# A change to a kernel

A Trainium2 kernel in Tile. Each change is traced through the code before it is run; then its result is given, and at the end why.

## The inputs

From the reference program:

~~~python
D_MODEL = 2048
BATCH = 1
SEQ = 256
DEPTH = 1
CTX_LEN = 256
GRID_W = 64
HEAD_DIM = 64
N_Q_HEADS = D_MODEL // (2 * HEAD_DIM)
N_KV_HEADS = N_Q_HEADS // 4
ATTN_WIDTH = N_Q_HEADS * HEAD_DIM
KV_WIDTH = N_KV_HEADS * HEAD_DIM
POOL_WINDOWS = (2, 4, 8, 16)
POOL_GROUPS = len(POOL_WINDOWS)
POOL_WIDTH = D_MODEL - ATTN_WIDTH
POOL_GROUP_DIM = POOL_WIDTH // POOL_GROUPS
MIX_WIDTH = ATTN_WIDTH + POOL_WIDTH
IN_WIDTH = ATTN_WIDTH + 2 * KV_WIDTH + POOL_WIDTH
D_FF = 4 * D_MODEL
WINDOW = 128
BLOCK = 128
ROPE_BASE = 10000.0
N_MOD = 6
EPS = 1e-6
NEG_INF = -1e30
HEAD_DIM_2 = 128
N_HEADS = 4
BRANCH_WIDTH = N_HEADS * HEAD_DIM_2
N_BRANCHES = 4
DIFF_DIM = HEAD_DIM_2 // 2
IDX_HEADS = 16
IDX_DIM = 64
TOPK_MAX = 256
DILATED_CONFIGS = ((128, 1), (512, 4), (2048, 16))
N_BUCKETS = 32
MAX_DISTANCE = 2048
BLOCK_Q = 128
RMS_EPS = 1e-6
N_BIAS_HEADS = 3 * N_HEADS
QKV_COLS = 3 * BRANCH_WIDTH
IN_OFFSETS = tuple(int(o) for o in np.cumsum(IN_SIZES)[:-1])
def setup_inputs(seed=0):
    out = dict(first_inputs(seed))
    for name, value in second_inputs(seed + 1).items():
        if name != "x":
            out[name + "_2"] = value
    return out
def setup_inputs(seed=0):
    import zlib
    import numpy as np
    out = dict(_drawn_inputs(seed))
    spreads = {}
    factors = {'ctx': 2.785,
     'norm_attn_w': 8.0,
     'norm_mlp_w': 4.705,
     'attn_sink': 8.0,
     'diff_lq1_2': 200.0,
     'diff_lk1_2': 6.645,
     'diff_lq2_2': 45.368,
     'diff_lk2_2': 14.811,
     'diff_subln_w_2': 4.587}
    for name, (base, spread) in spreads.items():
        noise = np.random.default_rng([zlib.crc32(name.encode()), seed]).standard_normal(out[name].shape)
        drawn = base * np.exp(spread * noise) if base else spread * noise
        out[name] = jnp.asarray(drawn.astype(out[name].dtype))
    for name, factor in factors.items():
        out[name] = (out[name] * factor).astype(out[name].dtype)
    return out
~~~

## The kernel

This version passes the check below. Parts that the changes do not touch are left out, as marked.

~~~python
from collections import deque
from contextlib import ExitStack
import concourse.bass as bass
import concourse.tile as tile
from concourse import mybir
from concourse._compat import with_exitstack
FP32 = mybir.dt.float32
F32R = mybir.dt.float32r
AF = mybir.ActivationFunctionType
OP = mybir.AluOpType
AX = mybir.AxisListType
PSUM = bass.MemoryType.PSUM
DRAM = bass.MemoryType.DRAM
D = 2048
T = 256
EPS = 1e-6
NEG = -1e30
# ... lines 18 to 24 stand in the diff
C1_COS, C1_SIN, C1_SEL, C1_N = 0, 128, 256, 258
C2_TRI, C2_CNT, C2_CAUSAL, C2_SCORE, C2_N = 0, 256, 512, 768, 1024
Z0, GATE0, DSA0, IDXQ0, IDXK0, FOX0, FOXF0, DIFF0, DIL0 = 0, 2048, 10240, 11776, 12800, 12880, 14416, 14420, 15956
@with_exitstack
def two_blocks_kernel(ctx: ExitStack, tc: tile.TileContext, I, out: bass.AP):
    nc = tc.nc
    ctx.enter_context(tc.manual_schedule())
    V, S, G, PE = nc.vector, nc.scalar, nc.gpsimd, nc.tensor
    const = ctx.enter_context(tc.tile_pool(name="const", bufs=1))
    raw_p = ctx.enter_context(tc.tile_pool(name="raw", bufs=RAW))
    w_p = ctx.enter_context(tc.tile_pool(name="w", bufs=5))
    xr = ctx.enter_context(tc.tile_pool(name="xr", bufs=8))
    nat = ctx.enter_context(tc.tile_pool(name="nat", bufs=1))
    dram = ctx.enter_context(tc.tile_pool(name="scratch", bufs=1, space=DRAM))
    ps_p = ctx.enter_context(tc.tile_pool(name="ps", bufs=1, space=PSUM))
    banks = {"acc": 4, "ada": 1, "b": 3}
    def bank(shape, name="bk", tag="b"):
        return ps_p.tile(shape, FP32, tag=tag, name=name, bufs=banks[tag])
    def xtile(tag, dt=F32R, shape=(128, 4, 256)):
        return xr.tile(list(shape), dt, tag=tag, name="x" + tag)
    def act(out_, in_, func=AF.Copy, **kw):
        S.activation(out=out_, in_=in_, func=func, **kw)
    def sub_lo(lo, full, hi):
        V.tensor_tensor(out=lo, in0=full, in1=hi.bitcast(FP32), op=OP.subtract)
    def bc(ap, shape):
        return ap.to_broadcast(shape)
    hp, lp, cq = deque(), deque(), deque()
    ctx_on = [False]
    def step(q):
        while q:
            try:
                next(q[0])
                return True
            except StopIteration:
                q.popleft()
        return False
    lp_rate, due = [1.0], [0.0]
    def beside(w):
        due[0] += w
        while due[0] >= 1:
            due[0] -= 1
            step(lp)
    def tick():
        if not step(hp) and ctx_on[0]:
            step(cq)
        beside(lp_rate[0])
    def drain(q):
        while step(q):
# ... lines 73 to 75 left out
    AHEAD = 3
    extra = dict(pool=None, until=0, live=0, main=0)
    from_extra, with_issue = set(), {}
    w_units, wtiles = [], {}
    accs = {}
    after_item, g_part = {}, []
# ... lines 82 to 93 left out
    def issue():
# ... lines 95 to 97 left out
        if items[i][1] is None:
# ... lines 99 to 112 left out
        if i in with_issue:
            with_issue.pop(i)()
        if it[0] == "w":
            _, parts, kt, n = it
            v = r[:, 0:kt * n].rearrange("p (k n) -> p k n", k=kt)
            for src, c0, c1 in parts:
                nc.sync.dma_start(v[:, :, c0:c1], src.rearrange("(k p) n -> p k n", p=128))
# ... lines 120 to 126 left out
    def prep():
# ... lines 128 to 132 left out
        while i not in raws:
            issue()
        r = raws[i]
        if it[0] == "w":
            _, parts, kt, n = it
            kh = kt // 2
            wh = w_p.tile([128, kh, n], F32R, tag="wh", name="wh")
            wl = w_p.tile([128, kh, n], F32R, tag="wl", name="wl")
            src = r[h] if parts is None else r[:, h * kh:(h + 1) * kh, :]
            act(wh, src)
            sub_lo(wl, src, wh)
            wtiles[i, h] = (wh, wl)
            state["uw"] += 1
            done = h == 1
        elif it[0] == "av":
            _, key, k, _ = it
            rf = r.rearrange("p k n -> p (k n)")
            c = cst[:, k, 0:1]
            if not g_part:
                g_part.append(extra["pool"].tile([128, 2048], FP32, tag="raw", name="g_part", bufs=RAW_EXTRA))
                V.tensor_scalar(g_part[0], rf, c, None, op0=OP.mult)
            else:
                for h_ in range(2):
                    s_ = slice(1024 * h_, 1024 * h_ + 1024)
                    V.scalar_tensor_tensor(out=g_part[0][:, s_], in0=rf[:, s_], scalar=c, in1=g_part[0][:, s_],
                                           op0=OP.mult, op1=OP.add)
            done = True
        else:
            kind, key, k, _ = it
            n_k = 4 if kind == "ak" else FILL if key == ("g", 5) else 16
            n = r.shape[2]
            if k == 0:
                accs[key] = bank([128, n], "adab", "ada")
            for j in range(4):
# ... lines 167 to 173 stand in the diff
        if done:
            raws.pop(i)
            if it[1] is None:
                return
            extra["live" if i in from_extra else "main"] -= 1
            issue()
# ... lines 180 to 182 left out
    def ahead(n=AHEAD):
        while n and state["uw"] < min(w_used[0] + AHEAD, len(w_units)) and not (
                state["hold"] is not None and state["up"] >= state["hold"] and next_kind() != "w"):
            prep()
            n -= 1
    def take(i, h, n=AHEAD):
        w_used[0] += 1
        while (i, h) not in wtiles:
            prep()
        ahead(n)
        return wtiles.pop((i, h))
    def mm3(acc, xs, wh, wl, first, last):
        hi, lo = xs
        PE.matmul(out=acc, lhsT=hi, rhs=wh, start=first, stop=False)
        PE.matmul(out=acc, lhsT=hi, rhs=wl, start=False, stop=False)
        PE.matmul(out=acc, lhsT=lo, rhs=wh, start=False, stop=last)
    def use_item(i, k0, klast, pairs, ticks=True):
        kt = items[i][2]
        kh = kt // 2
        for h in range(2):
            wh, wl = take(i, h)
            for j in range(kh):
                k = k0 + h * kh + j
                for acc, lhs in pairs:
                    mm3(acc, lhs(k), wh[:, j], wl[:, j], k == 0, k == klast)
            if ticks:
                tick()
    def new_acc(n=512):
        return bank([128, n], "acc", "acc")
    def block(idx, lhs, n=512):
        a = [new_acc(n) for _ in range(2)]
# ... lines 214 to 220 left out
    def pair(order, lhs, before=None):
        acc = [[new_acc() for _ in range(2)] for _ in range(2)]
        n = max(g for _, g, _ in order)
        for e, g, i in order:
            if before:
                before(g)
            use_item(i, 4 * g, 4 * n + 3, [(acc[e][t], (lambda k, t=t: lhs(k, t))) for t in range(2)])
        return acc
# ... lines 229 to 233 left out
    def w_block(w, r0, c0, kts=16, n=512):
        return [add_w("w", [(w[r0 + 512 * g:r0 + 512 * (g + 1), c0:c0 + n], 0, n)], 4, n) for g in range(kts // 4)]
    w_ada, w_in, w_out = I["w_ada"][0], I["w_in"][0], I["w_out"][0]
    w_up, w_down = I["w_mlp_up"][0], I["w_mlp_down"][0]
    w_in2, w_out2 = I["w_in_2"][0], I["w_out_2"][0]
    w_br = I["w_branch_2"][0]
    COLS = {"q0": 0, "q1": 512, "kv": 1024, "u0": 1536, "u1": 2048}
    win_blk = {}
    GROUPS = ((0, 2), (2, 2), (4, 4), (8, 4), (12, 4))
    LAST = len(GROUPS) - 1
    def ada_k(chunk, g, k):
        k0, n = GROUPS[g]
        c = chunk * D + k0 * 128
        add_direct("ak", ("col", chunk, g), k, w_ada[512 * k:512 * (k + 1), c:c + n * 128])
    ada_q, KINDS = deque(), []
    for key, chunk in (("g", 2), ("mod", 4), ("mod", 3)):
        for k in range(16):
            ada_q.append(((key, chunk), k, w_ada[128 * k:128 * (k + 1), chunk * D:(chunk + 1) * D]))
    def ada_n(n):
        for _ in range(n):
            if ada_q:
                add_direct(KINDS.pop(0) if KINDS else "an", *ada_q.popleft())
# ... lines 256 to 259 left out
    IN_ORDER = (("q0", "q1", "u0", "u1", "kv"),) * LAST + (("kv", "u0", "u1", "q0", "q1"),)
    for g, (k0, n) in enumerate(GROUPS):
        nxt = [(c, g + 1, k) for c in range(2) for k in range(4)] if g < LAST else []
        for nm in IN_ORDER[g]:
            win_blk[nm, g] = add_w("w", [(w_in[128 * k0:128 * (k0 + n), COLS[nm]:COLS[nm] + 512], 0, 512)], n, 512)
            for _ in range(2):
                if nxt:
                    ada_k(*nxt.pop(0))
                elif g == LAST and len(ada_q) > 48 - ADA_IN:
                    ada_n(1)
    wo_blk = {}
    def add_wo(n, g):
        wo_blk[n, g] = add_w("w", [(w_out[512 * g:512 * (g + 1), 512 * n:512 * n + 512], 0, 512)], 4, 512)
    for n in range(4):
        for g in (2, 3):
            add_wo(n, g)
            ada_n(ADA_POOL)
    for n in (0, 2):
        for g in (0, 1):
            for e in (0, 1):
                add_wo(n + e, g)
                ada_n(ADA_REST)
    assert not ada_q
    up_blk, down_blk, fill_unit = {}, {}, []
    for k in range(16):
        ada_q.append((("g", 5), k, w_ada[128 * k:128 * (k + 1), 5 * D:6 * D]))
    KINDS.extend(["an"] * FILL + ["av"] * (16 - FILL))
# ... lines 287 to 291 left out
    for c in range(4):
        for n in range(4):
            up_blk[c, n] = []
            for e, g in BOTH if c + n == 0 else [] if c == 0 and n == 1 else [(0, g) for g in range(4)]:
                up_blk[c, n].append((e, g, wtile(w_up, 512 * g, c * 2048 + (n + e) * 512)))
                if c:
                    count[0] += 1
                    ada_n(count[0] % 2)
                elif n + g + e == 0:
                    fill_unit.append(len(units))
                    ada_n(FILL)
        for n in range(4):
            down_blk[c, n] = [wtile(w_down, c * 2048 + 512 * g, n * 512) for g in range(4)]
    assert not ada_q
    def pair_w(w, r0, c0, c1, order):
        return [(e, g, wtile(w, r0 + 512 * g, (c0, c1)[e])) for e, g in order]
    in2 = {}
    for nm, c0, nb in (("dsa", DSA0, 3), ("sm", 0, 0), ("idx", IDXQ0, 2), ("fox", FOX0, 3), ("diff", DIFF0, 3),
                       ("dil", DIL0, 3), ("z", Z0, 4)):
        if nm == "sm":
            in2["sm"] = [add_w("w", None, 16, 84)]
        else:
            if nm == "dsa":
                in2["dsa", 0] = pair_w(w_in2, 0, c0, c0 + 512, LATE)
            for j in range(2 if nm == "dsa" else 0, nb):
                in2[nm, j] = w_block(w_in2, 0, c0 + 512 * j)
    br_blk = {}
    for n in range(4):
        for b in range(4):
            in2["gate", b, n] = w_block(w_in2, 0, GATE0 + b * D + n * 512)
            br_blk[b, n] = [add_w("w", [(w_br[b, :, n * 512:(n + 1) * 512], 0, 512)], 4, 512)]
    wo2_blk = [pair_w(w_out2, 0, 0, 512, LATE), *(w_block(w_out2, 0, 512 * n) for n in (2, 3))]
    narrow = []
    def ahead_of(i):
        return narrow
    ident = const.tile([128, 128], FP32, name="ident")
# ... lines 328 to 336 stand in the diff
    extra.update(pool=b1, until=up_blk[1, 0][0][2])
    for _ in range(2):
        issue()
    xn = nat.tile([128, 2, D], FP32, tag="n1", name="xn")
    cn = nat.tile([128, 2, D], FP32, tag="n2", name="cn")
    def load_x(t):
        def f():
            nc.sync.dma_start(xn[:, t], I["x"][0, t * 128:(t + 1) * 128, :])
        return f
    def load_ctx(t):
        def f():
            nc.sync.dma_start(cn[:, t], I["ctx"][0, t * 128:(t + 1) * 128, :])
        return f
# ... lines 350 to 360 stand in the diff
    with_issue[win_blk["u0", 0]] = load_ctx(1)
    for _ in range(RAW + RAW_EXTRA - 2):
        issue()
    sink = b1.tile([128, 8, 2, 2], FP32, name="sink", bufs=1)
    a = I["attn_sink"]
    sink1 = b1.tile([128, 16], FP32, name="sink1", bufs=1)
    G.dma_start(sink1, bass.AP(tensor=a.tensor, offset=a.offset, ap=[[0, 128], [1, 16]]))
    gb = {}
    def gate_bias(chunk):
        gb[chunk] = b1.tile([128, 512], FP32, tag="gb", name="gb", bufs=1)
        G.memset(gb[chunk], 0.0)
        a = I["b_ada"]
        for n in range(4):
            G.dma_start(gb[chunk][32 * n:32 * n + 1, :], bass.AP(tensor=a.tensor, offset=a.offset + chunk * D + n * 512,
# ... lines 375 to 390 stand in the diff
    bt = const.tile([128, 96], FP32, name="bt")
    naw, nmw, fnw, nw2, psc = (vt[:, a:b] for a, b in ((0, 16), (16, 32), (32, 48), (48, 64), (64, 72)))
    fnw2c = const.tile([128, 16], FP32, name="fnw2c")
    def vectors():
        bk = bank([128, 4, 128])
        PE.transpose(bk[:, 0, 0:72], vrows, ident[0:72, 0:72])
        PE.transpose(bk[:, 1, 0:96], brows, ident[0:96, 0:96])
        V.tensor_copy(out=vt, in_=bk[:, 0, 0:72])
        V.tensor_copy(out=bt, in_=bk[:, 1, 0:96])
        V.tensor_tensor(out=fnw2c, in0=fnw, in1=nw2, op=OP.mult)
    gate_bias(2)
    identr = b1.tile([128, 128], F32R, name="identr", bufs=1)
    V.tensor_copy(out=identr, in_=ident)
    maskr = b1.tile([128, 2, 128], F32R, name="maskr", bufs=1)
    mask = b1.tile([128, 2, 128], FP32, tag="p", name="mask")
    G.dma_start(mask, I["mask"])
    V.tensor_copy(out=maskr, in_=mask)
    sink8 = b1.tile([128, 8, 2, 2], FP32, name="sink8", bufs=1)
    V.tensor_copy(out=sink, in_=bc(sink1.rearrange("p (a e) -> p a e", e=2)[:, :, None, :], [128, 8, 2, 2]))
    V.tensor_scalar(sink8, sink, 8.0, None, op0=OP.mult)
    def rstd_of(ss, n, name, width=D):
        r = const.tile([128, n], FP32, tag="rstd", name=name, bufs=6)
        V.tensor_scalar(r, ss, 1.0 / width, EPS, op0=OP.mult, op1=OP.add)
        G.tensor_tensor(out=r, in0=r, in1=half_neg[:, 0:n], op=OP.pow)
        return r
    def squares(x2d, ss_col, pool, j=None):
        if j is None:
            j = pool.tile([128, 512], FP32, tag="rm", name="junk")
        act(j, x2d, AF.Square, accum_out=ss_col)
    ss0 = const.tile([128, 4, 4], FP32, name="ss0")
    sum0 = const.tile([128, 4], FP32, name="sum0")
    def first_norm(src, t, i):
        for q in range(4):
            squares(src[:, t, q * 512:(q + 1) * 512], ss0[:, i, q:q + 1], b1)
        V.tensor_reduce(out=sum0[:, i:i + 1], in_=ss0[:, i], axis=AX.X, op=OP.add)
# ... lines 426 to 433 left out
    sh_col = const.tile([128, 16, 2], FP32, name="sh_col")
    sc_col = const.tile([128, 16, 2], FP32, name="sc_col")
    shm_col = const.tile([128, 16], FP32, name="shm_col")
    scm_col = const.tile([128, 16], FP32, name="scm_col")
# ... lines 438 to 440 left out
        V.scalar_tensor_tensor(out=lo, in0=src, scalar=sc, in1=hi.bitcast(FP32), op0=OP.mult, op1=OP.subtract)
    def affine(src, hi, lo, pr, k0, sc, sh):
        v = b1.tile([128, 2, 256], FP32, tag="v", name="v")
        for j in range(2):
            k = k0 + 2 * pr + j
# ... lines 446 to 448 left out
    cq.append(ctx_norm())
    def first_cols(rows, chunk, g):
        if chunk == 0:
            colbs[g] = bank([128, 2, 4, 2], "colb")
        hp.append(first_cols_post(rows, chunk, g, colbs[g]))
        if chunk == 1:
            hp.append(h_group(g, 0))
            cq.append(h_group(g, 1))
    def first_cols_post(rows, chunk, g, colb):
        k0, n = GROUPS[g]
        for m in range(n):
            PE.matmul(out=colb[:, chunk, m, :], lhsT=rows[:, m * 128:(m + 1) * 128], rhs=c1[:, C1_SEL:C1_SEL + 2],
                      start=True, stop=True)
        s = slice(k0, k0 + n)
        b = bc(bt[:, 16 * chunk + k0:16 * chunk + k0 + n, None], [128, n, 2])
        if chunk == 0:
            V.tensor_tensor(out=sh_col[:, s], in0=colb[:, 0, 0:n], in1=b, op=OP.add)
        else:
            V.tensor_tensor(out=sc_col[:, s], in0=colb[:, 1, 0:n], in1=b, op=OP.add)
            V.scalar_tensor_tensor(out=sc_col[:, s], in0=sc_col[:, s], scalar=1.0,
                                   in1=bc(naw[:, s, None], [128, n, 2]), op0=OP.add, op1=OP.mult)
        yield
    def mod_cols(rows, chunk):
        bk = bank([128, 4, 4], "colr")
        for m in range(4):
            PE.matmul(out=bk[:, m, :], lhsT=rows[:, m * 128:(m + 1) * 128], rhs=ident[:, 0:128:32], start=True, stop=True)
        dst = shm_col if chunk == 3 else scm_col
        V.tensor_tensor(out=dst.rearrange("p (j m) -> p m j", j=4), in0=bk,
                        in1=bt[:, 16 * chunk:16 * chunk + 16].rearrange("p (j m) -> p m j", j=4), op=OP.add)
        if chunk == 4:
# ... lines 479 to 491 stand in the diff
        k0, n = GROUPS[g]
        hi, lo = xtile(tag), xtile(tag)
        for pr in range(n // 2):
            bk = bank([128, 2, 256])
            for j in range(2):
                k = k0 + 2 * pr + j
                for t in range(2):
                    PE.transpose(bk[:, j, t * 128:(t + 1) * 128], src[:, t, k * 128:(k + 1) * 128], ident)
            affine(bk, hi, lo, pr, k0, sc_col[:, :, w], sh_col[:, :, w])
            dst += [(hi[:, 2 * pr + j], lo[:, 2 * pr + j]) for j in range(2)]
            yield
    proj = {}
    def emit_until(i):
        while units[state["up"]][0] < i:
            prep()
    def in_block(nm, g, more=False):
        i = win_blk[nm, g]
# ... lines 509 to 522 stand in the diff
                        k = h * n // 2 + j
                        hi, lo = w[k0 + k]
                        mm3(a[2 * iw + t], (hi[:, s], lo[:, s]), wh[:, j], wl[:, j], k == 0, k == n - 1)
                        if more:
                            tick()
                    tick()
        for (nm_, t), ac in zip(keys, a):
            if nm_ not in proj:
                proj[nm_] = xtile("R" if nm_ in ("kv", "kvc") else "X", FP32, (128, 2, 512))
# ... lines 532 to 537 left out
    drain(hp)
    emit_until(win_blk["q0", 0])
    for _ in range(2):
        prep()
    while len(hx) < 2:
        step(hp)
    for g in range(LAST):
        for nm in IN_ORDER[g]:
            if g == 0 and nm == CTX_AT:
                ctx_on[0] = True
            in_block(nm, g)
    cos = [c1[:, C1_COS + 64 * t:C1_COS + 64 * (t + 1)] for t in range(2)]
    sin = [c1[:, C1_SIN + 64 * t:C1_SIN + 64 * (t + 1)] for t in range(2)]
    def rope(ps, nh, t, tag):
        m = b1.tile([128, 512], FP32, tag="rm", name="rm")[:, 0:nh * 64]
# ... lines 553 to 555 left out
        for b in range(2):
            V.tensor_tensor(out=m5[:, :, :, b, :], in0=p5[:, :, :, 1 - b, :],
                            in1=bc(s4[:, None, :, b, :], [128, nh, 2, 16]), op=OP.mult)
        yield
        V.tensor_tensor(out=p3, in0=p3, in1=bc(cos[t][:, None, :], [128, nh, 64]), op=OP.mult)
        yield
        for a in range(nh // 4):
            r = b1.tile([128, 4, 2, 64], FP32, tag=tag, name="dup")
            hs = slice(4 * a, 4 * a + 4)
            V.tensor_tensor(out=r, in0=bc(p3[:, hs, None, :], [128, 4, 2, 64]), in1=bc(m3[:, hs, None, :], [128, 4, 2, 64]),
# ... lines 566 to 568 left out
    for t in range(2):
        G.dma_start(x1[:, t], I["x"][0, t * 128:(t + 1) * 128, :])
    KH, KL = [], []
    QS = []
    def dup_t(dst, src):
        PE.transpose(dst, src.rearrange("p b d -> p (b d)"), ident)
    def k_post(j):
# ... lines 576 to 578 left out
        else:
            kr = b1.tile([128, 4, 2, 64], FP32, tag="p", name="dup")
            V.tensor_copy(out=kr, in_=bc(proj["kvc"][:, j - 2, 0:256].rearrange("p (h d) -> p h d", h=4)[:, :, None, :],
                                         [128, 4, 2, 64]))
            yield
        for _ in range(LAGK):
            yield
        bk = bank([128, 4, 128])
# ... lines 587 to 593 left out
    def q_post(qb, t):
# ... lines 595 to 599 left out
        for _ in range(LAG):
            yield
        for a, r in enumerate(rs[-2:]):
            bk = bank([128, 4, 128])
# ... lines 604 to 611 left out
    def pool(a):
        un = proj[f"u{a}"]
        pm, pw = (xtile("X", FP32, (128, 2, 2, 256)) for _ in range(2))
        G.dma_start(pm, I["pool_mat"][2 * a:2 * a + 2].rearrange("g (k p) t -> p g k t", p=128))
        G.dma_start(pw, I["pool_w"][0, 2 * a:2 * a + 2].rearrange("g (k p) d -> p g k d", p=128))
# ... lines 617 to 619 left out
        for g in range(2):
            bk = bank([128, 2, 256])
# ... lines 622 to 625 left out
            pt = b1.tile([128, 2, 256], FP32, tag="p", name="pt")
# ... lines 627 to 629 left out
        for g in range(2):
            bk = bank([128, 2, 256])
# ... lines 632 to 642 left out
    for _ in range(2):
        KH.append(xtile("R", shape=(128, 2, 512)))
        KL.append(xtile("R", shape=(128, 2, 512)))
    for j in (2, 0, 3, 1):
        hp.append(k_post(j))
    vn = [proj[nm][:, t, 256:512] for nm in ("kv", "kvc") for t in range(2)]
    for a in range(2):
        in_block(f"u{a}", LAST, True)
        hp.append(pool(a))
    in_block("q0", LAST, True)
    QS.append(nat.tile([128, 16, 256], F32R, tag="n2", name="QS"))
    for t in range(2):
        hp.append(q_post(0, t))
    in_block("q1", LAST, True)
    while "pool" not in done:
        step(hp)
    lp.extend(hp)
    hp.clear()
    for t in range(2):
        lp.append(q_post(1, t))
    negm = b1.tile([128, 32], FP32, name="negm", bufs=1)
    psum_ = b1.tile([128, 32], FP32, name="psum_", bufs=1)
    esk = b1.tile([128, 32], FP32, name="esk", bufs=1)
    rcp = b1.tile([128, 32], FP32, name="rcp", bufs=1)
    sinkf, sink8f = (e.rearrange("p a t e -> p (a t e)") for e in (sink, sink8))
    def attn1():
        sb, pb, ob, fin = {}, {}, {}, []
        for u in range(32 + 4):
            if u < 32:
                h, t = 2 * (u // 4) + u % 2, u // 2 % 2
                g = h // 4
                s = bank([128, 512], "s", "acc")
# ... lines 675 to 679 left out
                mx = b1.tile([128, 1], FP32, tag="mx", name="mx")
                V.tensor_reduce(out=mx, in_=s, axis=AX.X, op=OP.max)
                V.tensor_scalar(negm[:, u:u + 1], mx, sink8f[:, u:u + 1], -0.125, op0=OP.max, op1=OP.mult)
                p = b1.tile([128, 512], FP32, tag="p", name="p")
# ... lines 684 to 688 left out
            if 0 <= w < 32 and w % 2 == 1:
                pair_, t = w // 4, w // 2 % 2
                g = pair_ // 2
                if t == 0:
                    ob[pair_] = bank([128, 2, 2, 128], "o")
# ... lines 694 to 698 left out
                if t == 1:
# ... lines 700 to 704 left out
                    rw = b1.tile([128, 2, 2, 64], FP32, tag="v", name="rw")
                    V.tensor_copy(out=rw, in_=bc(rcp[:, c].rearrange("p (t e) -> p t e", t=2)[:, :, :, None], [128, 2, 2, 64]))
                    o = b1.tile([128, 2, 128], FP32, tag="v", name="o")
# ... lines 708 to 710 left out
            if 0 <= u - 1 < 32:
                p = sb.pop(u - 1)
                bk = bank([128, 4, 128])
                for j in range(4):
                    PE.transpose(bk[:, j, :], p[:, j * 128:(j + 1) * 128], ident)
                pt = b1.tile([128, 4, 128], FP32, tag="pt", name="pt")
# ... lines 717 to 722 left out
            if fin and fin[0][3] < u:
                pair_, rw, o, _ = fin.pop()
                bk = ob.pop(pair_)
                for t in range(2):
                    PE.transpose(bk[:, 1, t, :], rw[:, t].rearrange("p e d -> p (e d)"), ident)
                V.tensor_tensor(out=o, in0=o, in1=bk[:, 1], op=OP.mult)
                if pair_ % 4 == 0:
                    mx_hi[pair_ // 4], mx_lo[pair_ // 4] = xtile("X"), xtile("X")
                hi, lo = (e[pair_ // 4][:, pair_ % 4] for e in (mx_hi, mx_lo))
                o = o.rearrange("p t n -> p (t n)")
# ... lines 733 to 750 stand in the diff
            V.tensor_tensor(out=o, in0=a[t], in1=g, op=OP.mult)
            V.tensor_tensor(out=xs, in0=xs, in1=o, op=OP.add)
            if square:
                squares(xs, ss1[:, t, n:n + 1], b1)
# ... lines 755 to 760 stand in the diff
            for h in range(2):
                wh, wl = take(i, h, 0)
                for j in range(2):
                    k = 4 * g + 2 * h + j
                    ahead(1)
                    for t in range(2):
                        mm3(a[t], fm(k, t), wh[:, j], wl[:, j], k == 8, k == 15)
                        beside(LP1)
                    if next_kind() == "an" and items[units[state["up"]][0]][0] == "an":
                        prep()
                        beside(LP1 * 1.4)
            while next_kind() == "an":
# ... lines 773 to 779 stand in the diff
    state["hold"] = fill_unit[0]
    xTs = []
    def x1_t(n):
        xt = xtile("R", FP32)
        xTs.append(xt)
        yield
        for pr in range(2):
            bk = bank([128, 2, 256])
            for j in range(2):
                for t in range(2):
                    c = n * 512 + (2 * pr + j) * 128
                    PE.transpose(bk[:, j, t * 128:(t + 1) * 128], x1[:, t, c:c + 128], ident)
            for j in range(2):
                k = 4 * n + 2 * pr + j
                act(xt[:, 2 * pr + j], bk[:, j], scale=scm_col[:, k:k + 1])
            yield
    for n in (0, 2):
        acc = [[new_acc() for _ in range(2)] for _ in range(2)]
        for g in (0, 1):
# ... lines 799 to 807 stand in the diff
    rs1 = rstd_of(sum1, 2, "rs1")
    while next_kind() == "an":
        prep()
    state["hold"] = None
    drain(hp)
    gate_bias(5)
    hm_hi, hm_lo = [], []
    rsb = bank([128, 256], "rsb")
    for t in range(2):
        dg = b1.tile([128, 128], FP32, tag="v", name="dg")
        V.tensor_scalar(dg, ident, rs1[:, t:t + 1], None, op0=OP.mult)
        PE.matmul(out=rsb[:, t * 128:(t + 1) * 128], lhsT=ones, rhs=dg, start=True, stop=True)
    def hm_group(n):
        hi, lo = xtile("X"), xtile("X")
        for pr in range(2):
            y = xTs[n][:, 2 * pr:2 * pr + 2]
            V.tensor_tensor(out=y, in0=y, in1=bc(rsb[:, None, :], [128, 2, 256]), op=OP.mult)
# ... lines 825 to 836 left out
    def have_hm(g):
        while len(hm_hi) <= g:
            assert step(hp)
    for n in range(4):
        hp.append(hm_group(n))
    macc = nat.tile([128, 2, D], FP32, tag="n2", name="macc")
    ss2 = const.tile([128, 2, 4], FP32, name="ss2")
    x2_hi, x2_lo = [], []
    def up_post(rs, hi, lo):
        for pr in range(2):
            bk = bank([128, 2, 256])
            for j in range(2):
                for t in range(2):
                    PE.transpose(bk[:, j, t * 128:(t + 1) * 128], rs[t][:, (2 * pr + j) * 128:(2 * pr + j + 1) * 128], ident)
            v = b1.tile([128, 2, 256], FP32, tag="v", name="v")
# ... lines 852 to 855 left out
    def x2_group(n):
        hi, lo = xtile("X"), xtile("X")
        yield
        for pr in range(2):
            bk = bank([128, 2, 256])
            for j in range(2):
                k = 4 * n + 2 * pr + j
                for t in range(2):
                    PE.transpose(bk[:, j, t * 128:(t + 1) * 128], x1[:, t, k * 128:(k + 1) * 128], ident)
# ... lines 865 to 870 left out
    relb = const.tile([32, 12], FP32, name="relb")
    dist_row = dram.tile([12, 383], FP32, name="dist_row")
    dist_bias = dram.tile([12, 128, 383], FP32, name="dist_bias")
    def dist_tables():
        G.dma_start(relb, I["rel_bias_2"])
        hot, vec = (b1.tile([128, 512], FP32, tag="rm", name=nm) for nm in ("hot", "vec"))
        G.dma_start(hot[0:32, 0:384], I["bucket_hot"])
        G.dma_start(vec[0:12, 0:384], I["dist_mask"])
        for _ in range(8):
            yield
        bk = bank([128, 384], "bias")
        PE.matmul(out=bk[0:12, :], lhsT=relb, rhs=hot[0:32, 0:384], start=True, stop=True)
        vec = vec[0:12, 0:384]
        V.tensor_tensor(out=vec, in0=bk[0:12, :], in1=vec, op=OP.add)
        for _ in range(2):
            yield
        G.dma_start(dist_row, vec[:, 0:383])
        yield
    def repeat(h):
        def f():
            nc.sync.dma_start(dist_bias[h], bass.AP(tensor=dist_row.tensor, offset=dist_row.offset + h * 383, ap=[[0, 128], [1, 383]]))
        return f
    for h in range(12):
        with_issue[down_blk[1, 0][0] + h] = repeat(h)
    fh = lhs_of(hm_hi, hm_lo)
# ... lines 896 to 903 stand in the diff
                both = pair(up_blk[c, n], fh, have_hm)
            a = both[n] if c == 0 and n < 2 else block([i for _, _, i in up_blk[c, n]], fh)
            rs = []
            for t in range(2):
                r = b1.tile([128, 512], FP32, tag="p", name="r")
                act(r, a[t], AF.Relu)
                rs.append(r)
            hi, lo = xtile("R"), xtile("R")
# ... lines 912 to 922 stand in the diff
                    act(m, a[t])
                elif c < 3:
                    V.tensor_tensor(out=m, in0=a[t], in1=m, op=OP.add)
                else:
                    xs = x1[:, t, n * 512:(n + 1) * 512]
# ... lines 928 to 930 left out
                    squares(xs, ss2[:, t, n:n + 1], b1)
            if c == 3:
                hp.append(x2_group(n))
    x2 = x1
    r12 = const.tile([128, 2], FP32, name="r12")
# ... lines 936 to 938 left out
    b2 = b2_stack.enter_context(tc.tile_pool(name="b2", bufs=2, reuse_waits="tile"))
    for h in range(2):
        narrow.append(b2.tile([128, 8, 84], FP32, tag="T", name="narrow"))
        for c0, n, at in ((IDXK0, 80, 0), (FOXF0, 4, 80)):
            G.dma_start(narrow[h][:, :, at:at + n], w_in2[1024 * h:1024 * h + 1024, c0:c0 + n].rearrange("(k p) n -> p k n", p=128))
    def wt(shape, name="w"):
        return b2.tile(list(shape), FP32, tag="w", name=name, bufs=6)
    def row_piece(r, vec, q):
        G.dma_start(r, bass.AP(tensor=vec.tensor, offset=vec.offset + q * 512, ap=[[0, 128], [1, 512]]))
        return r
    sum2 = const.tile([128, 2], FP32, name="sum2")
    V.tensor_reduce(out=sum2, in_=ss2, axis=AX.X, op=OP.add)
    rs2 = rstd_of(sum2, 2, "rs2")
    rows2 = [row_piece(wt([128, 512], "row"), I["final_norm_w"], q) for q in range(4)]
# ... lines 953 to 963 left out
        V.tensor_reduce(out=sum1, in_=ss1, axis=AX.X, op=OP.add)
        rs3 = rstd_of(sum1, 2, "rs3")
        V.tensor_tensor(out=r12, in0=rs2, in1=rs3, op=OP.mult)
        yield
    hp.append(x2_finish())
    c2 = b2.tile([128, C2_N], FP32, name="c2", bufs=1)
    G.dma_start(c2, I["c2"])
# ... lines 971 to 973 left out
    a = I["diff_subln_w_2"]
    G.dma_start(sw8, bass.AP(tensor=a.tensor, offset=a.offset, ap=[[0, 128], [1, 128]]))
    lqk = b2.tile([128, 4, 64], FP32, name="lqk", bufs=1)
    for i, nm in enumerate(("diff_lq1_2", "diff_lk1_2", "diff_lq2_2", "diff_lk2_2")):
        a = I[nm]
        G.dma_start(lqk[:, i], bass.AP(tensor=a.tensor, offset=a.offset, ap=[[0, 128], [1, 64]]))
    fb = b2.tile([128, 4], FP32, name="fb", bufs=1)
    a = I["fox_b_f_2"]
    G.dma_start(fb, bass.AP(tensor=a.tensor, offset=a.offset, ap=[[0, 128], [1, 4]]))
# ... lines 983 to 990 left out
        V.tensor_tensor(out=lam[:, 2:3], in0=lam[:, 0:1], in1=lam[:, 1:2], op=OP.subtract)
        V.tensor_scalar(lam[:, 3:4], lam[:, 2:3], 0.8 - 0.6, None, op0=OP.add)
        yield
    hp.append(tables())
    def bias_tile(h0):
        t = b2.tile([128, 4, 256], FP32, tag="T", name="T")
        G.dma_start(t, bass.AP(tensor=dist_bias.tensor, offset=dist_bias.offset + h0 * 128 * 383 + 127,
# ... lines 998 to 1001 left out
    def ensure(*names):
        for nm in names:
            while nm not in done:
                assert step(lp), nm
    def qk_post(nats, dst):
        yield
        for pr in range(2):
            bk = bank([128, 2, 256])
            for j in range(2):
                for t in range(2):
                    c = (2 * pr + j) * 128
                    PE.transpose(bk[:, j, t * 128:(t + 1) * 128], nats[t][:, c:c + 128], ident)
            if pr:
                act(dst[:, 2:4], bk)
            else:
                V.tensor_copy(out=dst[:, 0:2], in_=bk)
            yield
    def proj_t(idx, a=None, names=()):
# ... lines 1020 to 1027 left out
        dst = xtile("R", FP32)
        hp.append(qk_post(nats, dst))
        return dst
    ready = []
    def drain_r12():
        if not ready:
            drain(hp)
            ready.append(1)
    def proj_v(idx, *names):
        a = block(idx, f2)
        ensure(*names)
        dst = xtile("R", FP32, (128, 2, 512))
        for t in range(2):
            act(dst[:, t], a[t], scale=r12[:, t:t + 1])
        return dst
    def have_x2(g):
        while len(x2_hi) <= g:
            assert step(hp)
    def qkv(nm, names=((), ())):
        a = pair(in2[nm, 0], f2, have_x2) if nm == "dsa" else (None, None)
        QT[nm] = proj_t(in2[nm, 0], a[0], names[0])
# ... lines 1049 to 1052 left out
    def raw_scores(nm, u, part=None):
# ... lines 1054 to 1065 left out
        V.scalar_tensor_tensor(out=L, in0=s, scalar=scale, in1=b, op0=OP.mult, op1=OP.add)
# ... lines 1067 to 1069 left out
        V.tensor_reduce(out=st[:, 0, 0:nh], in_=L, axis=AX.X, op=OP.max)
# ... lines 1071 to 1079 left out
        bk = bank([128, 4, 128])
# ... lines 1081 to 1108 left out
    def store(b):
        def f(u, x):
            nm, pt, r = x
# ... lines 1112 to 1123 left out
    def dsa(qi, ki, w4):
        drain(hp)
# ... lines 1126 to 1165 left out
    def fox(f_nat):
        drain(hp)
        f = b2.tile([128, 5, 8], FP32, name="f", bufs=1)
        x, u, s, s2, ls = (f[:, i] for i in range(5))
        V.tensor_tensor(out=x.rearrange("p (t h) -> p t h", t=2), in0=f_nat, in1=bc(fb[:, None, :], [128, 2, 4]), op=OP.add)
        V.tensor_scalar(u, x, -1.0, None, op0=OP.mult)
        V.tensor_tensor(out=u, in0=u, in1=x, op=OP.max)
        act(u, u, AF.Exp, scale=-1.0)
        V.tensor_scalar(x, x, 0.0, None, op0=OP.min)
        V.tensor_scalar(s, u, 2.0, None, op0=OP.add)
        V.reciprocal(out=s, in_=s)
        V.tensor_tensor(out=s, in0=s, in1=u, op=OP.mult)
        V.tensor_tensor(out=s2, in0=s, in1=s, op=OP.mult)
# ... lines 1179 to 1183 left out
        V.scalar_tensor_tensor(out=ls, in0=ls, scalar=-2.0, in1=s, op0=OP.mult, op1=OP.mult)
        V.tensor_tensor(out=ls, in0=ls, in1=x, op=OP.add)
# ... lines 1186 to 1190 left out
        cq = b2.tile([128, 2, 4], FP32, name="cq", bufs=1)
        bk = bank([128, 2, 4])
        PE.matmul(out=bk[:, 0], lhsT=tri, rhs=ls[:, 0:4], start=True, stop=True)
        PE.matmul(out=bk[:, 1], lhsT=allones, rhs=ls[:, 0:4], start=True, stop=False)
        PE.matmul(out=bk[:, 1], lhsT=tri, rhs=ls[:, 4:8], start=False, stop=True)
        V.tensor_copy(out=cq, in_=bk)
# ... lines 1197 to 1209 left out
        V.tensor_tensor(out=a0, in0=a0, in1=bc(c2[:, None, C2_CAUSAL + 128:C2_CAUSAL + 256], [128, 4, 128]), op=OP.add)
        V.tensor_tensor(out=a1, in0=a1, in1=bc(c2[:, None, C2_CAUSAL:C2_CAUSAL + 256], [128, 4, 256]), op=OP.add)
# ... lines 1212 to 1216 left out
    def diff():
        drain(hp)
# ... lines 1219 to 1273 left out
    def dil():
        drain(hp)
# ... lines 1276 to 1292 left out
    for h in range(2):
        wh, wl = take(in2["sm"][0], h)
# ... lines 1295 to 1306 left out
        bk = bank([128, 2, 84])
# ... lines 1308 to 1315 left out
        bk = bank([128, 256])
# ... lines 1317 to 1336 left out
        bk = bank([128, 2, 256])
# ... lines 1338 to 1347 left out
    for b, nm in enumerate(("dsa", "fox", "diff", "dil")):
# ... lines 1349 to 1367 left out
    drain(hp)
# ... lines 1369 to 1401 left out
        V.tensor_tensor(out=xs, in0=a[t], in1=xs, op=OP.add)
# ... lines 1403 to 1406 left out
        V.tensor_reduce(out=sum2[:, t:t + 1], in_=ss2[:, t], axis=AX.X, op=OP.add)
        r = rstd_of(sum2[:, t:t + 1], 1, "rs4")
        xs = x2[:, t, 3 * 512:]
        V.tensor_tensor(out=xs, in0=xs, in1=w_row[3], op=OP.mult)
# ... lines 1411 to 1429 left out
        for h, (wh, wl) in enumerate(halves):
# ... lines 1431 to 1440 left out
def _constants():
# ... lines 1442 to 1446 left out
    ident = np.eye(128, dtype=f)
    c1 = np.zeros((128, C1_N), f)
# ... lines 1449 to 1501 left out
~~~

## The check

Each version is built for the chip and then run in the instruction-level simulator with its race detector on. The run must end, and the outputs must be finite and agree with the reference within bounds. A version can fail by a data race, a semaphore race, a deadlock, NaN or inf, wrong values, a read of memory that it has not written, or a refusal by the build. The simulator fills memory that was never written with NaN and refuses most reads of bytes that still belong to an earlier tile. Tile gives a tile its slot at its first write; tiles of one tag take their slots in the order in which the code first writes them, while other ready work may be reordered; a deadlock over slots is found when the kernel is built. The race detector takes semaphore waits and drains, with what follows from them, as order. Queue order serves between TensorE's matmuls and transposes, except in the row-tile case below; on another engine it does not order a compute instruction's write after an earlier compute instruction's read, whatever the distance. It also counts as data races, when nothing orders them, two engines on one PSUM bank and 32-partition quadrant, reads included; two matmuls from different row tiles of one tiling mode into one bank and quadrant; and two Pool instructions in which different Q7 cores both read or both write the same 16 partitions, the cores being counted from each operand's start partition. A wait on an engine's compute instruction covers its earlier compute instructions. Most reads of SBUF or PSUM bytes last written under another tensor's name are refused, padding included.

## Change 1, to the kernel above

~~~diff
--- before.py
+++ after.py
@@ -18,7 +18,7 @@
 LOWEST = -3e38
 TAKEN = -3.4e38
 RAW, RAW_EXTRA = 3, 2
-CTX_AT = "u0"
+CTX_AT = "q1"
 FILL, ADA_IN, ADA_POOL, ADA_REST = 4, 10, 4, 1
 LP1, LAG, LAGK = 1.1, 3, 2
 RATES = (1.2, 1.2, 1.2, 1.0)
@@ -167,7 +167,7 @@
                 PE.matmul(out=accs[key][32 * j:32 * j + 32, :], lhsT=cst[:, 4 * k + j if kind == "ak" else k, :],
                           rhs=r[:, j, :], start=k == 0, stop=k == n_k - 1)
             if k == n_k - 1:
-                rows = b1.tile([128, 512], FP32, tag="rows", name="rows", bufs=2)[:, 0:n]
+                rows = b1.tile([128, 512], FP32, tag="rows", name="rows", bufs=1)[:, 0:n]
                 act(rows, accs.pop(key))
                 after_item[key[0]](rows, *key[1:])
             done = True
@@ -328,9 +328,9 @@
     nc.sync.dma_start(ident, I["ident"])
     b1_stack = ctx.enter_context(ExitStack())
     b1 = b1_stack.enter_context(tc.tile_pool(name="b1", bufs=2, reuse_waits="tile"))
-    def rows_of(dst, r0, nm, n):
+    def rows_of(dst, r0, nm, n, q=S):
         a = I[nm]
-        S.dma_start(dst[r0:r0 + n, :], bass.AP(tensor=a.tensor, offset=a.offset, ap=[[128, n], [1, 128]]))
+        q.dma_start(dst[r0:r0 + n, :], bass.AP(tensor=a.tensor, offset=a.offset, ap=[[128, n], [1, 128]]))
     crows = b1.tile([32, 128], FP32, name="crows", bufs=1)
     rows_of(crows, 0, "c", 16)
     rows_of(crows, 16, "c_ctx", 16)
@@ -350,11 +350,17 @@
     c1 = b1.tile([128, C1_N], FP32, name="c1", bufs=1)
     vrows = b1.tile([72, 128], FP32, name="vrows", bufs=1)
     brows = b1.tile([96, 128], FP32, name="brows", bufs=1)
-    rows_of(brows, 0, "b_ada", 96)
-    S.dma_start(c1, I["c1"])
+    half_neg = const.tile([128, 8], FP32, name="half_neg")
+    G.memset(half_neg, -0.5)
+    warm = b1.tile([128, 1], FP32, name="warm", bufs=1)
+    act(warm, half_neg[:, 0:1], AF.Sigmoid)
+    cst = b1.tile([128, 16, 32], FP32, name="cst", bufs=1)
+    G.memset(cst, 0.0)
+    rows_of(brows, 0, "b_ada", 96, G)
+    G.dma_start(c1, I["c1"])
     for r0, nm, n in ((0, "norm_attn_w", 16), (16, "norm_mlp_w", 16), (32, "final_norm_w", 16), (48, "norm_w_2", 16),
                       (64, "pool_scale", 8)):
-        rows_of(vrows, r0, nm, n)
+        rows_of(vrows, r0, nm, n, G)
     with_issue[2] = load_x(0)
     with_issue[3] = load_x(1)
     with_issue[win_blk["q1", 0]] = load_ctx(0)
@@ -375,16 +381,10 @@
                                                                  ap=[[512, 1], [1, 512]]))
     ones = const.tile([128, 128], FP32, name="ones")
     G.memset(ones, 1.0)
-    half_neg = const.tile([128, 8], FP32, name="half_neg")
-    G.memset(half_neg, -0.5)
-    warm = b1.tile([128, 1], FP32, name="warm", bufs=1)
-    act(warm, half_neg[:, 0:1], AF.Sigmoid)
     bk = bank([128, 32])
     PE.transpose(bk, crows, ident[0:32, 0:32])
     sg = b1.tile([128, 32], FP32, name="sg", bufs=1)
     act(sg, bk, AF.Sigmoid)
-    cst = b1.tile([128, 16, 32], FP32, name="cst", bufs=1)
-    G.memset(cst, 0.0)
     V.tensor_tensor(out=cst[:, :, 0:2].rearrange("p k c -> p c k"), in0=bk.rearrange("p (c k) -> p c k", c=2),
                     in1=sg.rearrange("p (c k) -> p c k", c=2), op=OP.mult)
     vt = const.tile([128, 72], FP32, name="vt")
@@ -479,13 +479,23 @@
             V.scalar_tensor_tensor(out=dst, in0=dst, scalar=1.0, in1=nmw, op0=OP.add, op1=OP.mult)
         yield
     g_rows, colbs = {}, {}
+    gate_rows = {c: dram.tile([4, 512], FP32, name=f"gate{c}") for c in (2, 5)}
     after_item["col"] = first_cols
     after_item["mod"] = lambda rows, chunk: hp.append(mod_cols(rows, chunk))
+    def store_gate(chunk):
+        for n in range(4):
+            G.dma_start(gate_rows[chunk][n:n + 1, :], gb[chunk][32 * n:32 * n + 1, :])
+    def gate_row(chunk, n):
+        g = b1.tile([128, 512], FP32, tag="gt", name="g", bufs=1)
+        a = gate_rows[chunk]
+        G.dma_start(g, bass.AP(tensor=a.tensor, offset=a.offset + n * 512, ap=[[0, 128], [1, 512]]))
+        return g
     def g_done(rows, chunk):
-        g_rows[chunk] = rows
         if chunk == 2:
             V.tensor_tensor(out=gb[2], in0=rows, in1=gb[2], op=OP.add)
-            g_rows[2] = gb[2]
+            store_gate(2)
+        else:
+            g_rows[chunk] = rows
     after_item["g"] = g_done
     def h_group(g, w):
         src, dst, tag = ((xn, hx, "X"), (cn, hc, "R"))[w]
@@ -509,14 +519,16 @@
         k0, n = GROUPS[g]
         who = (hx, hc) if nm == "kv" else (hx,)
         a, keys = [], []
-        for h in range(2):
-            wh, wl = take(i, h)
-            for iw, w in enumerate(who):
-                while len(w) < k0 + n:
-                    assert step((hp, cq)[iw])
-                if h == 0:
-                    a += [new_acc() for _ in range(2)]
-                    keys += [(("kvc" if iw else nm), t) for t in range(2)]
+        ws = {}
+        for iw, w in enumerate(who):
+            while len(w) < k0 + n:
+                assert step((hp, cq)[iw])
+            a += [new_acc() for _ in range(2)]
+            keys += [(("kvc" if iw else nm), t) for t in range(2)]
+            for h in range(2):
+                if not iw:
+                    ws[h] = take(i, h)
+                wh, wl = ws[h]
                 for j in range(n // 2):
                     for t in range(2):
                         s = slice(t * 128, (t + 1) * 128)
@@ -733,18 +745,9 @@
                 act(hi, o)
                 sub_lo(lo, o, hi)
                 yield
-    def g_row(chunk, n):
-        bk = bank([128, 512], "grow")
-        PE.matmul(out=bk, lhsT=bc(ident[:, 32 * n:32 * n + 1], [128, 128]), rhs=g_rows[chunk], start=True, stop=chunk == 2)
-        if chunk == 5:
-            PE.matmul(out=bk, lhsT=ones, rhs=g_part[0][:, n * 512:(n + 1) * 512], start=False, stop=True)
-        g = b1.tile([128, 512], FP32, tag="rm", name="g")
-        act(g, bk)
-        return g
     fm = lhs_of(mx_hi, mx_lo)
     ss1 = const.tile([128, 2, 4], FP32, name="ss1")
-    def add_gated(a, n, square):
-        g = g_row(2, n)
+    def add_gated(a, n, square, g):
         for t in range(2):
             o = b1.tile([128, 512], FP32, tag="rm", name="o")
             xs = x1[:, t, n * 512:(n + 1) * 512]
@@ -755,6 +758,7 @@
     lp.append(attn1())
     state["hold"] = 0
     for n in range(4):
+        gate = gate_row(2, n)
         a = [new_acc() for _ in range(2)]
         for g in (2, 3):
             i = wo_blk[n, g]
@@ -773,7 +777,7 @@
                 prep()
                 beside(LP1 * 1.4)
             ahead()
-        add_gated(a, n, False)
+        add_gated(a, n, False, gate)
         del a
     while not done["scores"]:
         step(lp)
@@ -799,9 +803,11 @@
             if g:
                 drain(lp)
             for e in range(2):
+                if g:
+                    gate = gate_row(2, n + e)
                 use_item(wo_blk[n + e, g], 4 * g, 7, [(acc[e][t], (lambda k, t=t: fm(k, t))) for t in range(2)])
                 if g:
-                    add_gated(acc[e], n + e, True)
+                    add_gated(acc[e], n + e, True, gate)
                     hp.append(x1_t(n + e))
     sum1 = const.tile([128, 2], FP32, name="sum1")
     V.tensor_reduce(out=sum1, in_=ss1, axis=AX.X, op=OP.add)
@@ -896,8 +902,7 @@
     for c in range(4):
         if c == 1:
             lp.append(dist_tables())
-            V.tensor_tensor(out=gb[5], in0=g_rows[5], in1=gb[5], op=OP.add)
-            g_rows[5] = gb[5]
+            V.tensor_tensor(out=gb[5], in0=g_rows.pop(5), in1=gb[5], op=OP.add)
         h_hi, h_lo = [], []
         for n in range(4):
             if c + n == 0:
@@ -912,11 +917,18 @@
             h_hi.append(hi)
             h_lo.append(lo)
             hp.append(up_post(rs, hi, lo))
+            if c == 3 and n == 0:
+                bk = bank([128, 512], "gsum", "ada")
+                for j in range(4):
+                    PE.matmul(out=bk[32 * j:32 * j + 32, :], lhsT=ones[:, 0:32], rhs=g_part[0][:, 512 * j:512 * j + 512],
+                              start=True, stop=True)
+                V.tensor_tensor(out=gb[5], in0=bk, in1=gb[5], op=OP.add)
+                store_gate(5)
         fd = lhs_of(h_hi, h_lo)
         for n in range(4):
+            if c == 3:
+                g = gate_row(5, n)
             a = block(down_blk[c, n], fd)
-            if c == 3:
-                g = g_row(5, n)
             for t in range(2):
                 m = macc[:, t, n * 512:(n + 1) * 512]
                 if c == 0:
~~~

### Trace

1. The hunks in order.
- `CTX_AT` "u0" → "q1": context steps begin one block earlier in group 0.
- `rows` goes from 2 slots to 1.
- `rows_of` takes a queue; `brows`, `c1` and `vrows` load on `G`.
- `half_neg`, `warm`, `cst` and its memset move up, keeping their names.
- New DRAM tiles `gate2`/`gate5` [4, 512]; `store_gate` writes them, and `gate_row` broadcasts one row into SBUF tag "gt", 1 slot. `g_done` for chunk 2 calls `store_gate(2)`.
- `in_block`: the stream loop is now outside the half loop, with both weight halves kept in `ws`.
- `g_row` is removed; `add_gated` receives the gate.
- `gate_row(2, n)` is called before the blocks of each n in the first wo loop, and before each g = 1 block in the second.
- Chunk 5: `g_rows.pop(5)`, then a partition sum of `g_part` into an "ada" bank at c = 3, n = 0, then `store_gate(5)` and `gate_row(5, n)` before each down block.

2. Does `ctx_norm` run before `cn` is loaded? The loads ride on issuing items ("q1",0) and ("u0",0). Two preps precede the blocks. `take(q0,0)` preps ak0, ak1 and q1h0; `take(q0,1)` preps q1h1, ak2 and ak3. Five items were issued up front and each finished one issues another, so u0 has been issued before `in_block("q1", 0)`. Both loads precede the context steps in code.

3. `rows` with one slot: can it lock up? At the start, `emit_until(win_blk["q0", 0])` preps chunk 1 of group 0 after `drain(hp)` has emitted the post step of chunk 0, so `act(rows B)` is emitted after the matmuls that read rows A. S then waits for PE. The PE stream after chunk 0 holds the `first_cols_post` matmuls, which need rows A, `c1` and a "b" bank, and then the chunk 1 matmuls into the single "ada" bank, freed by `act(rows A)`. None of the printed lines makes them need S work queued behind rows B, so this is a stall only. In steady state chunk 0 and chunk 1 completions lie four weight units apart (u0, u1), and look-ahead is capped at `w_used + 3`; several ticks fall between, each stepping `hp`, so the reader is emitted first. The chunk 5 rows stay until c = 1, and no later item makes rows.

4. Moved setup: `G.memset(half_neg)` precedes `act(warm, ...)`, and `G.memset(cst, 0.0)` precedes the V write of `cst[:, :, 0:2]`. These are ordinary tiles and Tile orders the pairs. GpSimd may issue plain DMAs.

5. `in_block` for kv, n = 4: stream 0 runs k = 0,1 (h 0) and 2,3 (h 1), with start at 0 and stop at 3; stream 1 repeats this on two other accumulators. That is four "acc" banks of four, with keys kv, kv, kvc, kvc as before. Weight tiles: h0 and h1 are held, and three are prepped ahead, 5 of `bufs=5`. The next take comes after the block has emitted its matmuls, so nothing is starved.

6. Who writes `gate_rows[2]` before the first `gate_row(2, 0)`? The writer is `store_gate(2)`, called from `g_done` when `k == n_k - 1`, that is k = 15 of key ("g", 2). The queue order is ("g",2) first, 16 items, then chunks 4 and 3.
- In the last group, `len(ada_q) > 48 - ADA_IN` lets 10 items out: k = 0..9. The last block there is q1, followed by k = 8 and 9.
- After wo(0,2), `ada_n(4)`: k = 10..13.
- After wo(0,3), `ada_n(4)`: k = 14, 15 and two items of chunk 4.
So the store is emitted only after both halves of wo(0,3) have been prepped.

7. Could look-ahead have reached k = 15 before the wo loop begins? Let W be `w_used` after `in_block("q1", LAST, True)`. `ahead` preps only while `state["uw"] < w_used + 3`. Weight units beyond W: wo(0,2)h0 → W+1, wo(0,2)h1 → W+2, then k = 10..13 at uw = W+2, then wo(0,3)h0 → W+3, where it stops at the latest. k = 14 and 15 stand behind wo(0,3)h1, at W+4. The printed lines between q1 and the loop step `hp`, move it to `lp`, allocate tiles and set `state["hold"] = 0`, with no `prep()`. Parts of the `pool` and `q_post` generators are left out, but an `ahead()` there would meet the same W+3 cap. Lines 256 to 259 are left out too; the cutoff at 38 remaining items bounds what the last group itself draws and agrees with ten draws in its ten places.

8. The first trip of the wo loop: `gate = gate_row(2, n)` with n = 0 is the first statement. It emits `G.dma_start(g, bass.AP(tensor=a.tensor, ...))`, reading 512 floats of `gate2` into 128 partitions. Items k = 14 and 15 are prepped later, by `while next_kind() == "an"` after wo(0,3) or just before it. Does a dependency put this right? Tile follows code order: a read before any write has no producer to wait on, and the later store can at most be made to wait for the read. The bytes are scratch that nothing has written. The Trainium skill's DMA page ("DMA: Bandwidth & Descriptors") says a DMA that reads what another wrote must wait for that DMA's completion semaphore; here no earlier write exists at all, so no wait can help. The old code called `g_row(2, n)` inside `add_gated`, after both g blocks and their "an" items, when `gb[2]` was complete. Moving the fetch up lost that.

9. Later trips: n = 1, 2, 3 fetch after k = 15 was stored, so they are in order. The second wo loop is in order too. The wrong row is n = 0 alone, and its gate multiplies `x1[:, t, 0:512]`.

10. Chunk 5: `g_part` is complete before the up-block at c = 3, since the 16 items of ("g",5) are queued during c = 0 and the early blocks of c = 1, 2 and 3: 4, then one every second block of 16 per c, giving 8 by the end of c = 1 and the remaining 4 within c = 2. The four matmuls write column tiles at partitions 0, 32, 64 and 96 of one bank, M = 32, each on its own quadrant with K = 128. The PSUM page ("PSUM — Partial Sum Buffer") gives `first_mm` clearing per bank and quadrant, so each start is independent. V reads one PSUM and one SBUF input, which is allowed. The "ada" bank is idle by then. `store_gate(5)` precedes `gate_row(5, 0)` in code. `gb[5]` sums bias, an-rows and av-part, as `g_row` did.

11. Tag of `gate2` and `gate5`: the names differ, and gate5's first write follows gate2's last read.

12. Weighing: slots, PSUM use and the loop swap hold. The certain fault, on every schedule, is the fetch of `gate2` row 0 ahead of its only writer. It should be met as a read of never-written scratch; NaN in the gate would be only its consequence, and a refusal while building is a smaller possibility. The forecast is an unwritten read.

Verdict before the run: it reads memory that it has not written, or goes out of bounds (chance of passing: 5 in 100).

### Result

The version produced NaN or inf.

~~~text
NonfiniteError: gate2_175 has 65536 nan elements, 100%
~~~

## Trying a fix

Step 8 found this fault: `gate2_175` is the DRAM tile of `gate_rows[2]`, and 65536 is the 128 × 512 broadcast of `gate_row(2, 0)`. A repair must place that fetch after the `store_gate(2)` item; only n = 0 needs it, so later prefetches stay.

~~~diff
--- before.py
+++ after.py
@@ -759,5 +759,6 @@
     state["hold"] = 0
     for n in range(4):
-        gate = gate_row(2, n)
+        if n:
+            gate = gate_row(2, n)
         a = [new_acc() for _ in range(2)]
         for g in (2, 3):
@@ -778,4 +779,6 @@
                 beside(LP1 * 1.4)
             ahead()
+        if n == 0:
+            gate = gate_row(2, n)
         add_gated(a, n, False, gate)
         del a
~~~

After wo(0,3), `while next_kind() == "an"` preps k = 14 and 15, so `store_gate(2)` precedes the fetch in code and Tile can make the fetch wait. Tag "gt" keeps its one slot and its order, n = 0 to 3, and no space is added. The remaining risk is a fault further on that the NaN hid, above all in the new chunk 5 sum; its printed order looks sound, so a pass is expected. Chance of passing: 85 in 100.

The patched version passed the check.

The run confirms that fetching the n = 0 gate last cures the fault; the patched version was not run on a chip. The patch moves that one fetch back behind its block; the other fetches stay ahead. The forecast's "After wo(0,3), `while next_kind() == "an"` preps k = 14 and 15" names one place; the `if` in the j loop can prep them earlier, even during wo(0,2). No other fetch needs mending.

## Why change 1 failed

The deciding rules are the check's NaN fill and the code's own order: Tile can make a read wait only for writes that stand before it in the code. Before the change no DRAM row stood between: `g_row(2, n)` read `gb[2]` by a matmul, after wo(0,3) had been taken and its "an" items prepped. A chip would be harmed: by the code, the early fetch reads stale DRAM and feeds `x1` (not run).

The trace in hindsight. The forecast was right in its cause: steps 6 to 8 place the fetch of row 0 ahead of its only store. Step 12 expected "a read of never-written scratch", with NaN "only its consequence"; it is one event, reported by its NaN.

Step 8 is loose on where k = 14 and 15 are prepped. The `if next_kind() == "an"` inside the j loop can prep them as soon as wo(0,3)'s second half is prepped, which `ahead(1)` can already do during wo(0,2). That is still after the fetch.

Step 9 is false in "its gate multiplies `x1[:, t, 0:512]`": in `add_gated` the gate multiplies `a[t]`, and the product is added to that slice of `x1`. Its finding that only the row of n = 0 is fetched too early stands.

Step 10 is false in "early blocks of c = 1, 2 and 3" and in "giving 8 by the end of c = 1". The count is 4 + 8 = 12 by the end of c = 1 and 16 by the middle of c = 2, with none in c = 3; its conclusion stands.

Steps 3 and 7 lean partly on left-out lines. The patched version keeps the single `rows` slot and the swapped loops, which settles the doubt of step 3 for the check; the NaN in the fetched row settles that of step 7.

To carry over. When a fetch is moved ahead of work whose look-ahead also emits the fetched data's producer, count the queued items to show that the store is emitted before the new place on the first trip, not only on later ones.
